# A change to a kernel

A Trainium2 kernel in Tile for eight cores. Each change is traced through the code before it is run; then its result is given, and at the end why.

## The inputs

From the reference program:

~~~python
D_MODEL = 1024
BATCH = 1
SEQ = 1024
DEPTH = 1
HEAD_DIM = 64
BLK = 128
NSA_HEADS = 4
NSA_CMP_LEN = 32
NSA_CMP_STRIDE = 16
NSA_CMP_HIDDEN = 256
NSA_SEL_BLK = 64
NSA_N_SEL = 16
NSA_N_LOCAL = 2
NSA_WINDOW = 512
SWA_HEADS = 8
SWA_KV_HEADS = 2
SWA_WINDOW = 128
SB_HEADS = 4
N_BUCKETS = 32
T5_MAX_DISTANCE = 4096
N_BIAS_HEADS = NSA_HEADS + SWA_HEADS
MIX_WIDTH = (NSA_HEADS + SWA_HEADS + SB_HEADS) * HEAD_DIM
D_FF = ((8 * D_MODEL // 3 + 255) // 256) * 256
IN_SPLITS = (NSA_HEADS * HEAD_DIM,
             HEAD_DIM, HEAD_DIM,
             HEAD_DIM, HEAD_DIM,
             HEAD_DIM, HEAD_DIM,
             3 * NSA_HEADS,
             SWA_HEADS * HEAD_DIM, SWA_KV_HEADS * HEAD_DIM, SWA_KV_HEADS * HEAD_DIM,
             SB_HEADS * HEAD_DIM, SB_HEADS * HEAD_DIM, SB_HEADS * HEAD_DIM)
IN_WIDTH = sum(IN_SPLITS)
RMS_EPS = 1e-6
FORCE_SCORE = 1e6
kernel_name = 'hybrid_nsa_swa_stickbreaking_block'
_drawn_inputs = setup_float32
def setup_float32(seed: int = 0) -> dict:
    key = jax.random.key(0)
    ks = jax.random.split(key, 18)
    nrm = lambda k, shape, sc: jax.random.normal(k, shape, jnp.float32) * sc
    gain = lambda k, shape: 1.0 + 0.05 * jax.random.normal(k, shape, jnp.float32)
    L = NSA_CMP_LEN
    return {
        'x': nrm(ks[0], (BATCH, SEQ, D_MODEL), 1.0),
        'rel_bias': nrm(ks[1], (N_BUCKETS, N_BIAS_HEADS), 0.2),
        'ln_attn_pre': gain(ks[2], (DEPTH, D_MODEL)),
        'w_in': nrm(ks[3], (DEPTH, D_MODEL, IN_WIDTH), D_MODEL ** -0.5),
        'nsa_cmp_pos': nrm(ks[4], (DEPTH, 2, L, HEAD_DIM), 0.2),
        'nsa_phi_w1': nrm(ks[5], (DEPTH, 2, L * HEAD_DIM, NSA_CMP_HIDDEN), (L * HEAD_DIM) ** -0.5),
        'nsa_phi_b1': nrm(ks[6], (DEPTH, 2, NSA_CMP_HIDDEN), 0.02),
        'nsa_phi_w2': nrm(ks[7], (DEPTH, 2, NSA_CMP_HIDDEN, HEAD_DIM), NSA_CMP_HIDDEN ** -0.5),
        'swa_sinks': nrm(ks[8], (DEPTH, SWA_HEADS), 0.5),
        'grp_norm_g': gain(ks[9], (DEPTH, MIX_WIDTH)),
        'w_out': nrm(ks[10], (DEPTH, MIX_WIDTH, D_MODEL), MIX_WIDTH ** -0.5),
        'ln_attn_post': gain(ks[11], (DEPTH, D_MODEL)),
        'ln_ffn_pre': gain(ks[12], (DEPTH, D_MODEL)),
        'ffn_w_gate': nrm(ks[13], (DEPTH, D_MODEL, D_FF), D_MODEL ** -0.5),
        'ffn_w_up': nrm(ks[14], (DEPTH, D_MODEL, D_FF), D_MODEL ** -0.5),
        'ffn_w_down': nrm(ks[15], (DEPTH, D_FF, D_MODEL), D_FF ** -0.5),
        'ln_ffn_post': gain(ks[16], (DEPTH, D_MODEL)),
    }
def setup_float32(seed=0):
    import zlib
    import numpy as np
    out = dict(_drawn_inputs(seed))
    spreads = {}
    factors = {'nsa_phi_b1': 4.82, 'swa_sinks': 7.31}
    for name, (base, spread) in spreads.items():
        noise = np.random.default_rng([zlib.crc32(name.encode()), seed]).standard_normal(out[name].shape)
        drawn = base * np.exp(spread * noise) if base else spread * noise
        out[name] = __import__('jax').numpy.asarray(drawn.astype(out[name].dtype))
    for name, factor in factors.items():
        out[name] = (out[name] * factor).astype(out[name].dtype)
    return out
def setup_inputs():
    return {k: jnp.asarray(v).astype(jnp.bfloat16) for k, v in setup_float32(0).items()}
~~~

## The kernel

This version passes the check below. Parts that the changes do not touch are left out, as marked.

~~~python
import contextlib
import numpy as np
import ml_dtypes
from concourse import mybir
import concourse.bass as bass
from concourse.replica_groups import get_cc_xor_peer_info
BF = mybir.dt.bfloat16
F32 = mybir.dt.float32
I32 = mybir.dt.int32
ACTF = mybir.ActivationFunctionType
ALU = mybir.AluOpType
NEG = -1e30
EPS = 1e-6
E30 = float(np.exp(-30.0))
L_LO = 2.0 ** -60
L_HI = 2.0 ** 60
# ... lines 17 to 67 left out
def kernel(tc, ins, outs):
    nc = tc.nc
    out = outs[0]
    groups = [list(range(8))]
    ET = mybir.EngineType
    oh_d = nc.inline_tensor(_onehot(), name="c_onehot")
# ... lines 74 to 77 left out
    with contextlib.ExitStack() as st:
        cp = st.enter_context(tc.sbuf_pool(name="cp", bufs=1))
        bp = st.enter_context(tc.sbuf_pool(name="bp", bufs=1))
        ap = st.enter_context(tc.sbuf_pool(name="ap", bufs=1))
        sp = st.enter_context(tc.sbuf_pool(name="sp", bufs=3))
        pp = st.enter_context(tc.psum_pool(name="pp", bufs=4))
        po = st.enter_context(tc.psum_pool(name="po", bufs=3))
        pm = st.enter_context(tc.psum_pool(name="pm", bufs=1))
        st.enter_context(tc.manual_schedule(engines={ET.PE, ET.Activation, ET.DVE, ET.SP, ET.Pool}))
        def mm(o, lhsT, rhs, start, stop):
            return nc.tensor.matmul(o, lhsT=lhsT, rhs=rhs, start=start, stop=stop, skip_group_check=True)
        def sbank(name, dt=F32, shape=(128, 512)):
            return pp.tile(list(shape), dt, name=name, tag="s")
        def obank(name):
            return po.tile([128, 512], F32, name=name, tag="o")
        def mbank(name, dt=F32, shape=(128, 512)):
            return pm.tile(list(shape), dt, name=name, tag="m")
        V, A, G = nc.vector, nc.scalar, nc.gpsimd
        A.preload_act_table_set("natural_log_exp_and_others")
        pid = nc.sync.partition_id()
        xk = cp.tile([128, 1024], BF, name="xk")
        nc.sync.dma_start(out=xk[:], in_=ins["x"][0][bass.ds(pid * 128, 128), :])
        cst = cp.tile([128, CW], BF, name="cst")
        nc.sync.dma_start(out=cst[:], in_=cst_d[bass.ds(pid, 1), :, :].squeeze(0))
        ident = cst[:, 0:128]
        tri = cst[:, 128:256]
        nones = cst[:, 256:384]
        perm = cst[:, 384:512]
        sel = cst[:, 512:640]
# ... lines 107 to 118 stand in the diff
        def ldwin(a, b):
# ... lines 120 to 125 stand in the diff
        w1 = cp.tile([128, 16, 64], BF, name="w1")
        posr = cp.tile([16, 128], BF, name="posr")
        b1 = cp.tile([64, 1], BF, name="b1")
        w2 = cp.tile([64, 2, 4, 64], BF, name="w2")
        snk = cp.tile([1, 8], BF, name="snk")
        grow2 = cp.tile([16, 128], BF, name="grow2")
        wo = bp.tile([128, 8, 1024], BF, name="wo", offset=0)
        gpost = cp.tile([128, 1024], BF, name="gpost")
        gfpost = cp.tile([128, 1024], BF, name="gfpost")
        V.tensor_copy(rb[32:36, :], oh[32:36, 2304:2320])
        V.tensor_copy(rb[0:32, 0:4], rb[0:32, 4:8])
        orow = cp.tile([1, 128], BF, name="orow")
        G.memset(orow[:], 1.0)
        vsel = cp.tile([1, 256], BF, name="vsel")
        G.memset(vsel[:], 0.0)
        G.memset(vsel[:, 64:192], 1.0)
        ones = cp.tile([128, 128], BF, name="ones")
        G.memset(ones[:], 1.0)
        QN = cp.tile([128, 2, 4, 128], BF, name="QN")
        QS = cp.tile([128, 2, 4, 128], BF, name="QS")
        QB = cp.tile([128, 4, 128], BF, name="QB")
        for q_ in (QN, QS):
            G.memset(q_[64:128, 0], 0.0)
            G.memset(q_[0:64, 1], 0.0)
        G.memset(QB[64:128, 0::2], 0.0)
        G.memset(QB[0:64, 1::2], 0.0)
        VA = ap.tile([128, 8, 4, 128], BF, name="VA", offset=18432)
        G.memset(VA[:, :, 0:3, 64:128], 1.0)
        G.memset(VA[:, :, 3, 0:64], 1.0)
        VC = cp.tile([64, 128], BF, name="VC")
        G.memset(VC[:], 1.0)
        scr = cp.tile([128, 1024], BF, name="scr")
        def rstd(ss, n, name):
            l = sp.tile([128, 1], F32, name=name + "l", tag="rl")
            A.activation(l[:], ss, ACTF.Ln, bias=EPS, scale=1.0 / n)
            r = sp.tile([128, 1], F32, name=name + "r", tag="rr")
            A.activation(r[:], l[:], ACTF.Exp, scale=-0.5)
            return r
        gcol = cp.tile([128, 24], F32, name="gcol")
        def norm_a(x, name):
            ss = sp.tile([128, 1], F32, name=name + "ss", tag="ss")
            A.activation(scr[:], x[:], ACTF.Square, accum_out=ss[:])
            r = rstd(ss[:], 1024, name)
            h = sp.tile([128, 1024], BF, name=name + "h", tag="hn", bufs=1)
            V.tensor_scalar(out=h[:], in0=x[:], scalar1=r[:], scalar2=None, op0=ALU.mult)
            return h
        def norm_b(h, gofs, name):
            hT = cp.tile([128, 8, 128], BF, name=name + "T", tag="hT", bufs=2)
            t = sbank(name + "tp", BF, (128, 1024))
            for k in range(8):
                nc.tensor.transpose(t[:, k * 128:(k + 1) * 128], h[:, k * 128:(k + 1) * 128], ident)
# ... lines 177 to 182 left out
        nc.tensor.transpose(gps[:], grow[:], ident[0:8, 0:8])
        V.tensor_copy(gcol[:, 0:8], gps[:])
        bA = sbank("bA")
        for q in range(16):
            mm(bA[:, q * 16:q * 16 + 16], oh[:, q * 128:q * 128 + 128], rb[:], q == 0, True)
        for q in range(16):
            mm(bA[0:16, 256 + q * 4:260 + q * 4], oh[:, 2048 + q * 16:2064 + q * 16], rb[:, 0:4], False, True)
# ... lines 190 to 193 left out
        hk = norm_b(hk_, 0, "hk")
# ... lines 195 to 200 left out
        nc.sync.dma_start(out=w1[:], in_=ins["nsa_phi_w1"][0, 0].rearrange("(l p) c -> p l c", p=128))
        nc.sync.dma_start(out=posr[:].rearrange("a (l d) -> a l d", l=2), in_=ins["nsa_cmp_pos"][0, 0].rearrange("(a l) d -> a l d", l=2))
        nc.sync.dma_start(out=b1[:], in_=ins["nsa_phi_b1"][0].rearrange("a c -> c a"))
        TA = cp.tile([128, 128, 8], BF, name="TA")
        TB = cp.tile([128, 32, 8], BF, name="TB")
        TC = cp.tile([63, 128, 4], BF, name="TC")
        nc.sync.dma_start(out=TA[:].rearrange("p c h -> p (c h)"),
                          in_=bass.AP(tensor=ebA_d, offset=113 * 8, ap=[[2048, 8], [8, 16], [1, 1024]]))
        nc.sync.dma_start(out=TB[:].rearrange("p c h -> p (c h)"),
                          in_=bass.AP(tensor=ebB_d, offset=113 * 8, ap=[[2048, 8], [8, 16], [1, 256]]))
        nc.sync.dma_start(out=TC[:].rearrange("p c h -> p (c h)"),
                          in_=bass.AP(tensor=ebC_d, offset=0, ap=[[8, 63], [1, 512]]))
        mineA = cp.tile([128, 640], BF, name="mineA")
        mineB = cp.tile([128, 512], BF, name="mineB")
        ka = sbank("ka")
        for k in range(8):
            mm(ka[:, 0:128], win[:, k, 256:384], hk[:, k, :], k == 0, k == 7)
        for g in range(2):
            for k in range(8):
                mm(ka[64 * g:64 * g + 64, 128:256], win[:, k, 384 + 128 * g:448 + 128 * g], hk[:, k, :], k == 0, k == 7)
        va = sbank("va")
        for k in range(8):
            mm(va[:, 0:128], hk[:, k, :], win[:, k, 384:640].rearrange("p (g c) -> p g c", g=2)[:, :, 64:128], k == 0, k == 7)
        V.tensor_copy(mineA[:, 0:256], ka[:, 0:256])
        for k in range(8):
            mm(va[:, 128:256], hk[:, k, :], win[:, k, 1292:1420], k == 0, k == 7)
        A.copy(mineA[:, 384:640], va[:, 0:256])
        for k in range(8):
            mm(ka[:, 256:384], win[:, k, 1164:1292], hk[:, k, :], k == 0, k == 7)
        evA = V.tensor_copy(mineA[:, 256:384], ka[:, 256:384])
        everyA = ap.tile([128, 8, 640], BF, name="everyA", offset=0)
        with tc.collective(replica_groups=groups, shared_outs=[everyA[:]], sems=1) as cc:
            (recv,) = cc.sems
            cc.remote_dma_broadcast_einops(everyA[:], mineA[:], remote_sem=recv, repeat="R p f -> S p R f")
# ... lines 235 to 243 stand in the diff
        nc.sync.dma_start(out=grow2[0:8, :], in_=ins["ln_ffn_pre"][0].rearrange("(k p) -> k p", p=128))
        gg = ins["grp_norm_g"][0]
        nc.sync.dma_start(out=grow2[8:10, :], in_=gg[0:256].rearrange("(k p) -> k p", p=128))
        nc.sync.dma_start(out=grow2[10:14, :].rearrange("t (g c) -> t g c", g=2),
                          in_=gg[256:768].rearrange("(g t c) -> t g c", g=2, t=4))
        nc.sync.dma_start(out=grow2[14:16, :], in_=gg[768:1024].rearrange("(k p) -> k p", p=128))
        hq_ = norm_a(xq, "hq")
        hq = norm_b(hq_, 0, "hq")
        def qproj(n, c0):
            ps = sbank("qp")
            for t in range(n):
                for k in range(8):
                    mm(ps[:, t * 128:(t + 1) * 128], win[:, k, c0 + 128 * t:c0 + 128 * t + 128], hq[:, k, :], k == 0, k == 7)
            return ps[:, 0:n * 128].rearrange("p (a i) -> p a i", a=n)
        def qcopy(b, o, i):
            if b == 0:
                A.mul(o, i, 0.125)
            else:
                V.tensor_scalar(out=o, in0=i, scalar1=0.125, scalar2=None, op0=ALU.mult)
        ps = qproj(2, 0)
        gl = mbank("gl")
        for k in range(8):
            mm(gl[:, 0:12], hq[:, k, :], win[:, k, 640:652], k == 0, k == 7)
        for b in range(2):
            for par in range(2):
                qcopy(b, QN[64 * b:64 * b + 64, b, par::2, :], ps[64 * par:64 * par + 64, :, :])
        gate = cp.tile([128, 12], F32, name="gate")
        A.activation(gate[:], gl[:, 0:12], ACTF.Exp, scale=-1.0)
        V.tensor_scalar(out=gate[:], in0=gate[:], scalar1=1.0, scalar2=None, op0=ALU.add)
# ... lines 273 to 275 left out
        pps = mbank("pps", BF, (128, 16))
        nc.tensor.transpose(pps[:], posr[:], ident[0:16, 0:16])
        posT = cp.tile([128, 16], BF, name="posT")
        V.tensor_copy(posT[:], pps[:])
        pb = mbank("pb")
# ... lines 281 to 283 left out
        V.tensor_tensor(out=cb[:], in0=pb[0:64, 0:1], in1=b1[:], op=ALU.add)
        ncb = cp.tile([64, 1], F32, name="ncb")
        V.tensor_scalar(out=ncb[:], in0=cb[:], scalar1=-1.0, scalar2=None, op0=ALU.mult)
        Gt = cp.tile([64, 3, 4, 128], BF, name="Gt")
        for x in range(3):
            gb = sbank("gb")
            for h in range(4):
                mm(gb[0:64, 128 * h:128 * h + 128], gateb[:, 4 * x + h:4 * x + h + 1].broadcast_to((128, 64)), ident, True, True)
# ... lines 292 to 303 stand in the diff
            mm(s[:], sel, everyA[:, 4 * hf:4 * hf + 4, 0:128], True, True)
            V.tensor_copy(kvd[0:64, hf * 512 + 1:hf * 512 + 513], s[0:64, :])
            A.copy(kvd[64:128, hf * 512:hf * 512 + 512], s[64:128, :])
        hps = mbank("hps")
        for l in range(16):
            rhs = bass.AP(tensor=kvd[:].tensor, offset=kvd[:].offset + 2 * l + 1, ap=[kvd[:].ap[0], [16, 63]])
            mm(hps[0:64, 0:63], w1[:, l, :], rhs, l == 0, l == 15)
        he = cp.tile([64, 63], F32, name="he")
        A.activation(he[:], hps[0:64, 0:63], ACTF.Exp, bias=ncb[:], scale=-1.0)
        V.tensor_scalar(out=he[:], in0=he[:], scalar1=1.0, scalar2=None, op0=ALU.add)
        V.reciprocal(he[:], he[:])
        hh = cp.tile([64, 64], BF, name="hh")
        G.memset(hh[:], 0.0)
        V.scalar_tensor_tensor(out=hh[:, 0:63], in0=hps[0:64, 0:63], scalar=cb[:], in1=he[:], op0=ALU.add, op1=ALU.mult)
        hall = cp.tile([64, 8, 64], BF, name="hall")
        with tc.collective(replica_groups=groups, shared_outs=[hall[:]], sems=1) as cc:
# ... lines 320 to 350 stand in the diff
        nc.sync.dma_start(out=wo[64:128, 2:6, :], in_=wod[512:768].rearrange("(t p) c -> p t c", p=64))
        nc.sync.dma_start(out=wo[:, 6:8, :], in_=wod[768:1024].rearrange("(k p) c -> p k c", p=128))
        nc.sync.dma_start(out=gpost[:], in_=ins["ln_attn_post"][0:1, :].broadcast_to((128, 1024)))
        nc.sync.dma_start(out=gfpost[:], in_=ins["ln_ffn_post"][0:1, :].broadcast_to((128, 1024)))
        wg = cp.tile([128, 8, FF], BF, name="wg")
        wu = cp.tile([128, 8, FF], BF, name="wu")
        wd = cp.tile([128, NFF, 1024], BF, name="wd")
        wgd = ins["ffn_w_gate"][0].rearrange("(k p) c -> p k c", p=128)
        wud = ins["ffn_w_up"][0].rearrange("(k p) c -> p k c", p=128)
        wdd = ins["ffn_w_down"][0].rearrange("(k p) c -> p k c", p=128)
        for (a, b) in ((0, 512), (512, 1024), (1024, 1408)):
            nc.sync.dma_start(out=wg[:, :, a:b], in_=wgd[:, :, a:b])
# ... lines 363 to 377 stand in the diff
            def fin_a(name, lrow, obase, lbase, o):
                lnl = sp.tile([128, 512], F32, name="lnl", tag="ab", bufs=3)
# ... lines 380 to 399 stand in the diff
                    o = banks[f"sw{g}"]
                    b = 64 * g
                    rl = fin_a(f"sw{g}", 64 - b, b, 64 - b, o)
                    V.tensor_tensor(out=mixT[b:b + 64, 2:6, :].rearrange("p a i -> p (a i)"), in0=o[b:b + 64, :], in1=rl[b:b + 64, :], op=ALU.mult)
            def sub_max(dst, key, h0, nh, lo, hi, rows=128):
                if mr is not None:
                    mm(dst, orow[:, 0:rows], mr[key][:, h0:h0 + nh, lo:hi], False, True)
            units = []
            def band_units(tiles, wmax, t0, kb_, vi, name, key):
                state = {}
                def bias_ap(w):
# ... lines 411 to 417 stand in the diff
                        state[js] = []
                        for x, j in enumerate(js):
                            w = min(wmax, W[j])
                            pv = ps[:, off:off + 4 * w].rearrange("p (h i) -> p h i", h=4)
                            mm(pv, perm, bias_ap(w), x == 0, False)
                            mm(pv, KA(1, j), QN[:, kb_, :, 16 * j:16 * j + w], False, True)
# ... lines 424 to 430 stand in the diff
                        for x, (j, off, w) in enumerate(state[js]):
                            mm(ov[:, :, 16 * j:16 * j + w], VA[:, j, vi, :], p[:, off:off + 4 * w].rearrange("p (h i) -> p h i", h=4),
                               first and x == 0, last)
                    return s0, s1
                n = len(tiles)
                for q, js in enumerate(tiles):
                    units.append(unit(js, q == 0, q == n - 1))
# ... lines 438 to 444 stand in the diff
                    ps = sbank("ss")
                    pv = ps[:].rearrange("p (j g h i) -> p j g h i", j=2, g=2, h=4)
                    mm(ps[:], perm, TB[:].rearrange("p c h -> p h c").unsqueeze(1).broadcast_to((128, 2, 8, 32)), True, False)
                    for jj in range(2):
                        j = 2 * jp + jj
                        w = min(32, 128 - 16 * j)
# ... lines 451 to 457 stand in the diff
                        j = 2 * jp + jj
                        w = min(32, 128 - 16 * j)
                        for g in range(2):
                            mm(banks[f"sw{g}"][:].rearrange("p (h i) -> p h i", h=4)[:, :, 16 * j:16 * j + w],
                               VA[:, j, 2 + g, :], pr[:, jj, g, :, 0:w], False, j == 7)
                return s0, s1
# ... lines 464 to 470 stand in the diff
                        V.tensor_copy(kcT[:], kcp[0:64, 0:64])
                        for q in range(4):
                            mm(kcp[0:63, 64:128], hall[:, 4 + q, 0:63], w2[:, 1, q, :], q == 0, q == 3)
                        V.tensor_copy(VC[0:63, 0:64], kcp[0:63, 64:128])
                    ps = sbank("sc")
# ... lines 476 to 494 stand in the diff
                    units[t - 2][1]()
                if t - 4 in fins:
                    fins[t - 4]()
            ts = cp.tile([64, 4, 128], BF, name="ts")
            V.tensor_tensor(out=ts[:].rearrange("p h i -> p (h i)"), in0=tmps[0][:], in1=tmps[1][:], op=ALU.add)
# ... lines 500 to 510 stand in the diff
        SB = {}
        def sb0(t):
            z = sbank("z")
            off = 0
            ent = []
            for x, j in enumerate(sb_tiles[t]):
                w = W[j]
                zv = z[:, off:off + 4 * w].rearrange("p (h i) -> p h i", h=4)
                for h in range(4):
                    mm(zv[:, h, :], everyB[:, j, 128 * (h // 2):128 * (h // 2) + 128], QB[:, h, 16 * j:128], x == 0 and h == 0, False)
                mm(zv[:, :, 0:16], ident, sbm.unsqueeze(1).broadcast_to((128, 4, 16)), False, True)
                ent.append((j, off, w))
                off += 4 * w
            ab = sp.tile([128, 512], F32, name="ab", tag="ab", bufs=3)
# ... lines 525 to 530 stand in the diff
        def sb1(t):
            z, ent, off, s = SB[t]
            mm(z[:, 0:off], tri, s[:], False, False)
            for (j, o, w) in ent:
                sps.append((j, s[:, o:o + 4 * w].rearrange("p (h i) -> p h i", h=4)))
            for (j, o, w) in ent:
                zv = z[:, o:o + 4 * w].rearrange("p (h i) -> p h i", h=4)
                for (j2, s2) in sps:
                    if j2 > j:
                        mm(zv[:, :, 16 * (j2 - j):w], nones, s2, False, False)
            a = sp.tile([128, 512], BF, name="a", tag="P", bufs=4)
            A.activation(a[:, 0:off], z[:, 0:off], ACTF.Exp)
            SB[t] = (a, ent)
        def sb2(t):
            a, ent = SB[t]
            for (j, o, w) in ent:
                av = a[:, o:o + 4 * w].rearrange("p (h i) -> p h i", h=4)
                for h in range(4):
                    b = 64 * (h % 2)
# ... lines 550 to 612 stand in the diff
        sq = ap.tile([128, 8, 128], BF, name="sq", offset=14336)
        rg = cp.tile([128, 3, 128], F32, name="rg")
        rgb = cp.tile([128, 3, 128], BF, name="rgb")
        mixn = ap.tile([128, 8, 128], BF, name="mixn", offset=16384)
        gsp = mbank("gsp")
        GR = [(0, 2), (2, 6), (6, 8)]
        for g, (a, b) in enumerate(GR):
            V.tensor_tensor(out=sq[:, a:b, :], in0=mixT[:, a:b, :], in1=mixT[:, a:b, :], op=ALU.mult)
            for k in range(a, b):
                mm(gsp[:, 128 * g:128 * g + 128], ones[:], sq[:, k, :], k == a, k == b - 1)
            A.activation(rg[:, g, :], gsp[:, 128 * g:128 * g + 128], ACTF.Ln, bias=EPS, scale=1.0 / (128 * (b - a)))
            A.activation(rgb[:, g, :], rg[:, g, :], ACTF.Exp, scale=-0.5)
        y = [sbank("y0"), sbank("y1")]
        for g, (a, b) in enumerate(GR):
            for k in range(a, b):
                V.scalar_tensor_tensor(out=mixn[:, k, :], in0=mixT[:, k, :], scalar=gcol[:, 16 + k:17 + k],
                                       in1=rgb[:, g, :], op0=ALU.mult, op1=ALU.mult)
                for hf in range(2):
                    mm(y[hf][:], mixn[:, k, :], wo[:, k, 512 * hf:512 * hf + 512], k == 0, k == 7)
        def post(ps2, gt, res, dst, name):
            s2 = sp.tile([128, 2], F32, name=name + "s2", tag="s2")
            for hf in range(2):
                A.activation(scr[:, 512 * hf:512 * hf + 512], ps2[hf][:], ACTF.Square, accum_out=s2[:, hf:hf + 1])
            ss = sp.tile([128, 1], F32, name=name + "ss", tag="ss")
            V.tensor_tensor(out=ss[:], in0=s2[:, 0:1], in1=s2[:, 1:2], op=ALU.add)
            r = rstd(ss[:], 1024, name)
            tmp = ap.tile([128, 1024], F32, name=name + "t", offset=10240)
            for hf in range(2):
                c = slice(512 * hf, 512 * hf + 512)
                V.scalar_tensor_tensor(out=tmp[:, c], in0=ps2[hf][:], scalar=r[:], in1=gt[:, c], op0=ALU.mult, op1=ALU.mult)
                V.tensor_tensor(out=dst[:, c], in0=tmp[:, c], in1=res[:, c], op=ALU.add)
        x1 = ap.tile([128, 1024], F32, name="x1", offset=0)
# ... lines 645 to 647 left out
        A.preload_act_table_set("silu_and_others")
        MASKN = 16
        def swap(dst, src, recv):
            for arm in tc.SwitchCoreId([ET.Pool], n=128):
                pi = get_cc_xor_peer_info(arm.logical, 1)
                assert bin(pi.peer_dma_mask).count("1") == MASKN
                cc.remote_dma(dst[:], src[:], remote_sem=recv, pid=pi.peer_pid, routing_id=pi.peer_routing_id,
                              dma_engine_mask=pi.peer_dma_mask)
            cc.wait_inc(recv, MASKN, acquire=[dst[:]])
        h2p = ap.tile([128, 8, 128], BF, name="h2p", offset=4096)
        fr = ap.tile([128, 1024], BF, name="fr", offset=8192)
        pair_cc = tc.collective(replica_groups=groups, stream="pair", shared_outs=[h2p[:], fr[:]], sems=2)
        cc = pair_cc.__enter__()
        swap(h2p, h2, cc.sems[0])
        actT = cp.tile([128, 2, NFF, 128], BF, name="actT", tag="e1")
        def gate_up(src, s, m0, n):
            g_ = sbank("fg")
            u_ = sbank("fu")
            for (ps, w) in ((g_, wg), (u_, wu)):
                for t in range(n):
                    for k in range(8):
                        mm(ps[:, t * 128:(t + 1) * 128], w[:, k, (m0 + t) * 128:(m0 + t + 1) * 128], src[:, k, :], k == 0, k == 7)
            sl = sp.tile([128, 512], BF, name="sl", tag="P", bufs=4)
            A.activation(sl[:, 0:n * 128], g_[:, 0:n * 128], ACTF.Silu)
            V.tensor_tensor(out=actT[:, s, m0:m0 + n, :].rearrange("p a i -> p (a i)"), in0=u_[:, 0:n * 128], in1=sl[:, 0:n * 128], op=ALU.mult)
# ... lines 673 to 675 left out
        A.preload_act_table_set("natural_log_exp_and_others")
# ... lines 677 to 683 left out
        fs = ap.tile([128, 1024], BF, name="fs", offset=6144)
        A.copy(fs[:, 0:512], fp[0][:])
        V.tensor_copy(fs[:, 512:1024], fp[1][:])
        swap(fr, fs, cc.sems[1])
        pair_cc.__exit__(None, None, None)
        f = down(0, False)
        for hf in range(2):
            mm(f[hf][:], ident, fr[:, 512 * hf:512 * hf + 512], False, True)
        x2 = ap.tile([128, 1024], BF, name="x2", offset=18432)
        post(f, gfpost, x1, x2, "p2")
# ... lines 694 to 699 stand in the diff
~~~

## The check

Each version is built for the chip and then run in the instruction-level simulator with its race detector on. The run must end, and the outputs must be finite and agree with the reference within bounds. A version can fail by a data race, a semaphore race, a deadlock, NaN or inf, wrong values, a read of memory that it has not written, or a refusal by the build. The simulator fills memory that was never written with NaN and refuses most reads of bytes that still belong to an earlier tile. Tile gives a tile its slot at its first write; tiles of one tag take their slots in the order in which the code first writes them, while other ready work may be reordered; a deadlock over slots is found when the kernel is built.

## Change 1, to the kernel above

~~~diff
--- before.py
+++ after.py
@@ -107,12 +107,6 @@
         flip63 = cst[0:63, 640:703]
         sbm = cst[:, 704:720]
         emp = cst[0:1, 720:848]
-        rb = cp.tile([36, 16], BF, name="rb")
-        nc.sync.dma_start(out=rb[0:32, 4:16], in_=ins["rel_bias"][:, :])
-        oh = cp.tile([36, 2320], BF, name="oh", tag="e1")
-        nc.sync.dma_start(out=oh[:], in_=oh_d[bass.ds(pid, 1), :, :].squeeze(0))
-        grow = cp.tile([8, 128], BF, name="grow")
-        nc.sync.dma_start(out=grow[:], in_=ins["ln_attn_pre"][0].rearrange("(k p) -> k p", p=128))
         big = bp.tile([128, 8, 2188], BF, name="win", offset=0)
         win = big
         wr = ins["w_in"][0].rearrange("(k p) c -> p k c", p=128)
@@ -120,6 +114,12 @@
             return nc.sync.dma_start(out=win[:, :, a:b], in_=wr[:, :, a:b])
         ldwin(256, 652)
         ldwin(1164, 1420)
+        rb = cp.tile([36, 16], BF, name="rb")
+        nc.sync.dma_start(out=rb[0:32, 4:16], in_=ins["rel_bias"][:, :])
+        oh = cp.tile([36, 2320], BF, name="oh", tag="e1")
+        nc.sync.dma_start(out=oh[:], in_=oh_d[bass.ds(pid, 1), :, :].squeeze(0))
+        grow = cp.tile([8, 128], BF, name="grow")
+        nc.sync.dma_start(out=grow[:], in_=ins["ln_attn_pre"][0].rearrange("(k p) -> k p", p=128))
         xq = cp.tile([128, 1024], BF, name="xq")
         nc.sync.dma_start(out=xq[:].unsqueeze(1), in_=ins["x"][0].rearrange("(i r) d -> i r d", r=8)[:, bass.ds(pid, 1), :])
         ldwin(0, 256)
@@ -235,9 +235,9 @@
             cc.wait_inc(recv, 16, acquire=[everyA[:]])
         def after(dma, ins_):
             tc.add_manual_dep(dma.ins, ins_.ins.name, mybir.DependencyInfo(mybir.DependencyClass.Sync, mybir.DependencyReason.DATA), reason="behind the exchange")
-        d = ldwin(652, 1164)
+        d = ldwin(1676, 2188)
         after(d, evA)
-        ldwin(1676, 2188)
+        ldwin(652, 1164)
         ldwin(1420, 1676)
         nc.sync.dma_start(out=w2[:], in_=ins["nsa_phi_w2"][0].rearrange("v (q p) d -> p v q d", p=64))
         nc.sync.dma_start(out=snk[:], in_=ins["swa_sinks"][:, :])
@@ -292,12 +292,12 @@
             (A.copy if x % 2 == 0 else V.tensor_copy)(Gt[:, x].rearrange("p h i -> p (h i)"), gb[0:64, :])
         er4 = cp.tile([1, 4, 128], BF, name="er4")
         V.tensor_copy(er4[:], emp.unsqueeze(1).broadcast_to((1, 4, 128)))
-        ps = qproj(4, 652)
-        for b in range(2):
-            for par in range(2):
-                qcopy(b, QS[64 * b:64 * b + 64, b, par::2, :], ps[64 * par:64 * par + 64, 2 * b:2 * b + 2, :])
         def KA(t, j):
             return everyA[:, j, t * 128:(t + 1) * 128]
+        for v, (c, o) in enumerate([(384, 0), (448, 0), (512, 0), (576, 64)]):
+            for j2 in range(2):
+                js = slice(4 * j2, 4 * j2 + 4)
+                G.tensor_copy(VA[:, js, v, o:o + 64], everyA[:, js, c:c + 64])
         kvd = cp.tile([128, 1025], BF, name="kvd")
         for hf in range(2):
             s = sbank("cs")
@@ -320,31 +320,6 @@
             (recv,) = cc.sems
             cc.remote_dma_broadcast_einops(hall[:], hh[:], remote_sem=recv, repeat="R p f -> S p R f")
             cc.wait_inc(recv, 16, acquire=[hall[:]])
-        kb = sbank("kb")
-        for t in range(2):
-            for k in range(8):
-                mm(kb[:, t * 128:t * 128 + 128], win[:, k, 1676 + 128 * t:1804 + 128 * t], hk[:, k, :], k == 0, k == 7)
-        V.tensor_copy(mineB[:, 0:256], kb[:, 0:256])
-        vb = sbank("vb")
-        for k in range(8):
-            mm(vb[:, 0:256], hk[:, k, :], win[:, k, 1932:2188], k == 0, k == 7)
-        V.tensor_copy(mineB[:, 256:512], vb[:, 0:256])
-        everyB = ap.tile([128, 8, 512], BF, name="everyB", offset=10240)
-        with tc.collective(replica_groups=groups, shared_outs=[everyB[:]], sems=1) as cc:
-            (recv,) = cc.sems
-            cc.remote_dma_broadcast_einops(everyB[:], mineB[:], remote_sem=recv, repeat="R p f -> S p R f")
-            cc.wait_inc(recv, 16, acquire=[everyB[:]])
-        ps = qproj(2, 1420)
-        for b in range(2):
-            qcopy(b, QB[64 * b:64 * b + 64, b::2, :], ps[64 * b:64 * b + 64])
-        for j2 in range(2):
-            js = slice(4 * j2, 4 * j2 + 4)
-            for v, (c, o) in enumerate([(384, 0), (448, 0), (512, 0), (576, 64)]):
-                G.tensor_copy(VA[:, js, v, o:o + 64], everyA[:, js, c:c + 64])
-        es = cp.tile([1, 8], F32, name="es")
-        A.activation(es[:], snk[:], ACTF.Exp)
-        esr = cp.tile([1, 8, 128], BF, name="esr")
-        V.tensor_copy(esr[:], es[:].unsqueeze(2).broadcast_to((1, 8, 128)))
         wod = ins["w_out"][0]
         nc.sync.dma_start(out=wo[:, 0:2, :], in_=wod[0:256].rearrange("(k p) c -> p k c", p=128))
         nc.sync.dma_start(out=wo[0:64, 2:6, :], in_=wod[256:512].rearrange("(t p) c -> p t c", p=64))
@@ -363,15 +338,51 @@
             nc.sync.dma_start(out=wu[:, :, a:b], in_=wud[:, :, a:b])
         for (a, b) in ((0, 4), (4, 8), (8, 11)):
             nc.sync.dma_start(out=wd[:, a:b, :], in_=wdd[:, a:b, :])
+        everyB = ap.tile([128, 8, 512], BF, name="everyB", offset=10240)
+        def hook_kv2():
+            kb = sbank("kb")
+            for t in range(2):
+                for k in range(8):
+                    mm(kb[:, t * 128:t * 128 + 128], win[:, k, 1676 + 128 * t:1804 + 128 * t], hk[:, k, :], k == 0, k == 7)
+            V.tensor_copy(mineB[:, 0:256], kb[:, 0:256])
+            vb = sbank("vb")
+            for k in range(8):
+                mm(vb[:, 0:256], hk[:, k, :], win[:, k, 1932:2188], k == 0, k == 7)
+            V.tensor_copy(mineB[:, 256:512], vb[:, 0:256])
+            with tc.collective(replica_groups=groups, shared_outs=[everyB[:]], sems=1) as cc:
+                (recv,) = cc.sems
+                cc.remote_dma_broadcast_einops(everyB[:], mineB[:], remote_sem=recv, repeat="R p f -> S p R f")
+                cc.wait_inc(recv, 16, acquire=[everyB[:]])
+        def hook_qs():
+            ps = qproj(4, 652)
+            for b in range(2):
+                for par in range(2):
+                    qcopy(b, QS[64 * b:64 * b + 64, b, par::2, :], ps[64 * par:64 * par + 64, 2 * b:2 * b + 2, :])
+        def hook_qb():
+            ps = qproj(2, 1420)
+            for b in range(2):
+                qcopy(b, QB[64 * b:64 * b + 64, b::2, :], ps[64 * b:64 * b + 64])
+        es = cp.tile([1, 8], F32, name="es")
+        A.activation(es[:], snk[:], ACTF.Exp)
+        esr = cp.tile([1, 8, 128], BF, name="esr")
+        V.tensor_copy(esr[:], es[:].unsqueeze(2).broadcast_to((1, 8, 128)))
         mixT = cp.tile([128, 8, 128], BF, name="mixT")
         W = [128 - 16 * j for j in range(8)]
-        okc = cp.tile([1, 8], F32, name="okc")
+        okc = cp.tile([1, 512], F32, name="okc")
+        G.memset(okc[:], 1.0)
         kcT = cp.tile([64, 64], BF, name="kcT")
-        def attention(mr, check):
+        def attention(mr=None, mrow=None, hooks=None):
             banks = {}
             tmps = {}
-            nok = [0]
-            def softmax_tile(ps, n, rows=128):
+            def softmax_tile(ps, n, rows=128, parts=()):
+                if mrow is not None:
+                    sc = sp.tile([128, 512], F32, name="sc", tag="ab", bufs=3)
+                    A.copy(sc[0:rows, 0:n], ps[0:rows, 0:n])
+                    red = sp.tile([1, 512], F32, name="red", tag="cl", bufs=1)
+                    G.tensor_reduce(out=red[:, 0:n], in_=sc[0:rows, 0:n], axis=mybir.AxisListType.C, op=ALU.max)
+                    for (dst, off, w) in parts:
+                        V.tensor_tensor(out=dst, in0=dst, in1=red[:, off:off + 4 * w].rearrange("p (h i) -> p h i", h=4)[:, :, 0:dst.shape[2]], op=ALU.max)
+                    return None
                 p = sp.tile([128, 512], BF, name="P", tag="P", bufs=4)
                 A.activation(p[0:rows, 0:n], ps[0:rows, 0:n], ACTF.Exp)
                 return p
@@ -380,20 +391,20 @@
                 rl = sp.tile([128, 512], BF, name="rl", tag="rlx", bufs=2)
                 A.activation(lnl[obase:obase + 64, :], o[lbase:lbase + 64, :], ACTF.Ln)
                 A.activation(rl[obase:obase + 64, :], lnl[obase:obase + 64, :], ACTF.Exp, scale=-1.0)
-                if check:
-                    c = nok[0]
-                    nok[0] += 1
-                    cl = sp.tile([128, 512], F32, name="cl", tag="cl", bufs=1)
-                    V.tensor_scalar(out=cl[0:1, :], in0=o[lbase:lbase + 1, :], scalar1=L_LO, scalar2=L_HI, op0=ALU.max, op1=ALU.min)
-                    V.scalar_tensor_tensor(out=cl[32:33, :], in0=cl[0:1, :], scalar=1.0, in1=o[lbase:lbase + 1, :],
-                                           op0=ALU.mult, op1=ALU.is_equal, accum_out=okc[:, c:c + 1])
+                if mr is None:
+                    lc = sp.tile([1, 512], F32, name="lc", tag="lc", bufs=1)
+                    V.tensor_copy(lc[:], o[lbase:lbase + 1, :])
+                    cl = sp.tile([1, 512], F32, name="cl", tag="cl", bufs=1)
+                    for lim, op in ((L_LO, ALU.is_ge), (L_HI, ALU.is_le)):
+                        G.tensor_scalar(out=cl[:], in0=lc[:], scalar1=lim, scalar2=None, op0=op)
+                        G.tensor_tensor(out=okc[:], in0=okc[:], in1=cl[:], op=ALU.mult)
                 return rl
             def fin_nsa(idx, name):
                 o = banks[name]
                 rl = fin_a(name, 64, 0, 64, o)
                 t = cp.tile([64, 512], BF, name=f"nt{idx}", tag=f"nt{idx}")
                 V.tensor_tensor(out=t[:], in0=o[0:64, :], in1=rl[0:64, :], op=ALU.mult)
-                V.tensor_tensor(out=t[:], in0=t[:], in1=Gt[:, idx].rearrange("p h i -> p (h i)"), op=ALU.mult)
+                G.tensor_tensor(out=t[:], in0=t[:], in1=Gt[:, idx].rearrange("p h i -> p (h i)"), op=ALU.mult)
                 tmps[idx] = t
             def fin_swa():
                 for g in range(2):
@@ -411,7 +422,7 @@
                     return TA[:, 0:w, t0:t0 + 4].rearrange("p c h -> p h c")
                 def unit(js, first, last):
                     def s0():
-                        if first:
+                        if first and mrow is None:
                             banks[name] = obank(name)
                         ps = sbank("sn")
                         off = 0
@@ -424,7 +435,7 @@
                             sub_max(pv, key, 0, 4, 16 * j, 16 * j + w)
                             state[js].append((j, off, w))
                             off += 4 * w
-                        state[(js, "p")] = softmax_tile(ps, off)
+                        state[(js, "p")] = softmax_tile(ps, off, 128, mrow and [(mrow[key][:, :, 16 * j:16 * j + w], o_, w) for (j, o_, w) in state[js]])
                     def s1():
                         p = state[(js, "p")]
                         ov = banks[name][:].rearrange("p (h i) -> p h i", h=4)
@@ -438,7 +449,7 @@
             def swa_unit(jp):
                 st_ = {}
                 def s0():
-                    if jp == 0:
+                    if jp == 0 and mrow is None:
                         for g in range(2):
                             banks[f"sw{g}"] = obank(f"osw{g}")
                             mm(banks[f"sw{g}"][:], vsel[:, 128 * g:128 * g + 128], (esr if mr is None else mr["esr"])[:, 4 * g:4 * g + 4, :], True, False)
@@ -451,7 +462,9 @@
                         for g in range(2):
                             mm(pv[:, jj, g, :, 0:w], KA(2, j), QS[:, g, :, 16 * j:16 * j + w], False, True)
                             sub_max(pv[:, jj, g, :, 0:w], "swa", 4 * g, 4, 16 * j, 16 * j + w)
-                    st_["p"] = softmax_tile(ps, 512)
+                    st_["p"] = softmax_tile(ps, 512, 128, mrow and [
+                        (mrow["swa"][:, 4 * g:4 * g + 4, 16 * (2 * jp + jj):min(128, 16 * (2 * jp + jj) + 32)], 256 * jj + 128 * g, 32)
+                        for jj in range(2) for g in range(2)])
                 def s1():
                     pr = st_["p"][:].rearrange("p (j g h i) -> p j g h i", j=2, g=2, h=4)
                     for jj in range(2):
@@ -464,7 +477,7 @@
             def cmp_unit():
                 st_ = {}
                 def s0():
-                    if mr is None:
+                    if mr is None and mrow is None:
                         kcp = mbank("kcp")
                         for q in range(4):
                             mm(kcp[0:64, 0:64], w2[:, 0, q, :], hall[:, q, :], q == 0, q == 3)
@@ -476,19 +489,25 @@
                     mm(ps[0:63, :], flip63, TC[:].rearrange("p c h -> p h c"), True, False)
                     mm(ps[0:63, :], kcT[:, 0:63], QN[0:64, 0, :, :], False, True)
                     sub_max(ps[0:63, :].rearrange("p (h i) -> p h i", h=4), "cmp", 0, 4, 0, 128, 63)
-                    st_["p"] = softmax_tile(ps, 512, 63)
+                    st_["p"] = softmax_tile(ps, 512, 63, mrow and [(mrow["cmp"][:], 0, 128)])
                 def s1():
                     banks["oc"] = oc = obank("oc")
                     mm(oc[:], vsel[:, 0:128], er4[:].rearrange("p h i -> p (h i)"), True, False)
                     mm(oc[:], VC[0:63, :], st_["p"][0:63, :], False, True)
                 return s0, s1
             band_units([(0,), (1, 7), (2, 6), (3, 5), (4,)], 128, 0, 0, 0, "oslc", "slc")
+            band_units([(0, 5), (1, 6), (2, 7), (3,), (4,)], 80, 4, 1, 1, "owin", "win")
             units.extend(swa_unit(jp) for jp in range(4))
-            band_units([(0, 5), (1, 6), (2, 7), (3,), (4,)], 80, 4, 1, 1, "owin", "win")
             units.append(cmp_unit())
-            fins = {4: lambda: fin_nsa(1, "oslc"), 8: fin_swa, 13: lambda: fin_nsa(2, "owin"), 14: lambda: fin_nsa(0, "oc")}
+            fins = {4: lambda: fin_nsa(1, "oslc"), 9: lambda: fin_nsa(2, "owin"), 13: fin_swa, 14: lambda: fin_nsa(0, "oc")}
             n = len(units)
+            if mrow is not None:
+                for s0, _ in units:
+                    s0()
+                return
             for t in range(n + 5):
+                if hooks and t in hooks:
+                    hooks[t]()
                 if t < n:
                     units[t][0]()
                 if 0 <= t - 2 < n:
@@ -500,11 +519,11 @@
             t2 = tmps[2][:].rearrange("p (h i) -> p h i", h=4)
             for par in range(2):
                 V.tensor_tensor(out=mixT[64 * par:64 * par + 64, 0:2, :], in0=ts[:, par::2, :], in1=t2[:, par::2, :], op=ALU.add)
-        attention(None, True)
+        attention(hooks={5: hook_kv2, 10: hook_qs, 14: hook_qb})
         okm = cp.tile([1, 1], F32, name="okm")
-        V.tensor_reduce(out=okm[:], in_=okc[:, 0:5], op=ALU.min, axis=mybir.AxisListType.X)
+        V.tensor_reduce(out=okm[:], in_=okc[:], op=ALU.min, axis=mybir.AxisListType.X)
         badf = cp.tile([1, 1], I32, name="badf")
-        V.tensor_scalar(out=badf[:], in0=okm[:], scalar1=511.5, scalar2=None, op0=ALU.is_lt)
+        V.tensor_scalar(out=badf[:], in0=okm[:], scalar1=0.5, scalar2=None, op0=ALU.is_lt)
         banks_sb = obank("osb")
         sps = []
         sb_tiles = [(7, 6, 5), (4,), (3,), (2,), (1,), (0,)]
@@ -525,6 +544,9 @@
             V.tensor_scalar(out=ab[:, 0:off], in0=z[:, 0:off], scalar1=30.0, scalar2=None, op0=ALU.min)
             A.activation(ab[:, 0:off], ab[:, 0:off], ACTF.Exp)
             A.activation(ab[:, 0:off], ab[:, 0:off], ACTF.Ln, bias=E30, scale=E30)
+            SB[t] = (z, ent, off, ab)
+        def sb0b(t):
+            z, ent, off, ab = SB[t]
             s = cp.tile([128, off], BF, name=f"spj{t}")
             V.scalar_tensor_tensor(out=s[:], in0=z[:, 0:off], scalar=30.0, in1=ab[:, 0:off], op0=ALU.max, op1=ALU.add)
             SB[t] = (z, ent, off, s)
@@ -550,63 +572,34 @@
                     mm(banks_sb[b:b + 64, 128 * (h // 2) + 16 * j:128 * (h // 2) + 128],
                        everyB[:, j, 256 + 64 * h:320 + 64 * h], av[:, h, :], j == 7 and h < 2, j == 0)
         nt = len(sb_tiles)
-        for t in range(nt + 3):
+        for t in range(nt + 4):
             if t < nt:
                 sb0(t)
             if 0 <= t - 1 < nt:
+                sb0b(t - 1)
                 sb1(t - 1)
             if 0 <= t - 2 < nt:
                 sb2(t - 2)
         V.tensor_copy(mixT[:, 6:8, :].rearrange("p a i -> p (a i)"), banks_sb[:, 0:256])
         bad = nc.values_load(badf[0:1, 0:1], min_val=0, max_val=1)
         with tc.If(bad > 0):
-            idf = cp.tile([128, 128], F32, name="idf", tag="e1")
-            V.tensor_copy(idf[:], ident)
+            mrow = {}
+            for key, heads, off in (("slc", 4, 16384), ("win", 4, 18432), ("swa", 8, 20480), ("cmp", 4, 24576)):
+                mrow[key] = bp.tile([1, heads, 128], F32, name="mrow_" + key, offset=off)
+                V.memset(mrow[key][:], -3e38)
+            attention(mrow=mrow)
+            skf = cp.tile([1, 8, 128], F32, name="skf", tag="e1")
+            V.tensor_copy(skf[:], snk[:].unsqueeze(2).broadcast_to((1, 8, 128)))
+            V.tensor_tensor(out=mrow["swa"][:], in0=mrow["swa"][:], in1=skf[:], op=ALU.max)
+            V.scalar_tensor_tensor(out=mrow["cmp"][:], in0=er4[:], scalar=1.0, in1=mrow["cmp"][:], op0=ALU.is_lt, op1=ALU.mult)
             mr = {}
-            def maxima(key, heads, kt, qap, tap, wmax):
-                row = bp.tile([1, heads, 128], F32, name="mrow" + key, offset=16384)
-                V.memset(row[:], -3e38)
-                for h in range(heads):
-                    for j in range(8):
-                        w = min(wmax, W[j])
-                        ps = sbank("gx")
-                        mm(ps[0:w, 0:128], tap(h, w), perm, True, False)
-                        mm(ps[0:w, 0:128], qap(h, 16 * j, 16 * j + w), kt(j), False, True)
-                        mc = sp.tile([128, 1], F32, name="mc", tag="ss")
-                        V.tensor_reduce(out=mc[0:w, :], in_=ps[0:w, 0:128], op=ALU.max, axis=mybir.AxisListType.X)
-                        pt = mbank("gt")
-                        nc.tensor.transpose(pt[0:1, 0:w], mc[0:w, :], idf[0:w, 0:w])
-                        V.tensor_tensor(out=row[:, h, 16 * j:16 * j + w], in0=row[:, h, 16 * j:16 * j + w], in1=pt[0:1, 0:w], op=ALU.max)
-                return row
-            def negate(key, row, heads):
-                nr = bp.tile([1, heads, 128], BF, name="nr_" + key, offset={"slc": 26624, "win": 27648, "swa": 28672, "cmp": 30720}[key])
-                V.tensor_scalar(out=nr[:], in0=row[:], scalar1=-1.0, scalar2=None, op0=ALU.mult)
-                mr[key] = nr
-            negate("slc", maxima("slc", 4, lambda j: KA(1, j), lambda h, a, b: QN[:, 0, h, a:b], lambda h, w: TA[:, 0:w, h], 128), 4)
-            negate("win", maxima("win", 4, lambda j: KA(1, j), lambda h, a, b: QN[:, 1, h, a:b], lambda h, w: TA[:, 0:w, 4 + h], 80), 4)
-            row = maxima("swa", 8, lambda j: KA(2, j), lambda h, a, b: QS[:, h // 4, h % 4, a:b], lambda h, w: TB[:, 0:w, h], 32)
-            skf = bp.tile([1, 8, 128], F32, name="skf", offset=20480)
-            V.tensor_copy(skf[:], snk[:].unsqueeze(2).broadcast_to((1, 8, 128)))
-            V.tensor_tensor(out=row[:], in0=row[:], in1=skf[:], op=ALU.max)
-            negate("swa", row, 8)
+            for key, heads, off in (("slc", 4, 26624), ("win", 4, 27648), ("swa", 8, 28672), ("cmp", 4, 30720)):
+                mr[key] = bp.tile([1, heads, 128], BF, name="nr_" + key, offset=off)
+                V.tensor_scalar(out=mr[key][:], in0=mrow[key][:], scalar1=-1.0, scalar2=None, op0=ALU.mult)
             V.tensor_tensor(out=skf[:], in0=skf[:], in1=mr["swa"][:], op=ALU.add)
             mr["esr"] = bp.tile([1, 8, 128], BF, name="esr2", offset=31744)
             A.activation(mr["esr"][:], skf[:], ACTF.Exp)
-            row = bp.tile([1, 4, 128], F32, name="mrowc", offset=16384)
-            for h in range(4):
-                ps = sbank("gx")
-                mm(ps[:, 0:63], TC[:, :, h], flip63, True, False)
-                mm(ps[:, 0:63], QN[0:64, 0, h, :], kcT[:, 0:63], False, True)
-                mc = sp.tile([128, 1], F32, name="mc", tag="ss")
-                V.tensor_reduce(out=mc[:], in_=ps[:, 0:63], op=ALU.max, axis=mybir.AxisListType.X)
-                pt = mbank("gt")
-                nc.tensor.transpose(pt[0:1, 0:128], mc[:], idf[:])
-                V.tensor_copy(row[:, h, :], pt[0:1, 0:128])
-            inv = bp.tile([1, 4, 128], F32, name="inv", offset=24576)
-            V.tensor_scalar(out=inv[:], in0=er4[:], scalar1=-1.0, scalar2=1.0, op0=ALU.mult, op1=ALU.add)
-            V.tensor_tensor(out=row[:], in0=row[:], in1=inv[:], op=ALU.mult)
-            negate("cmp", row, 4)
-            attention(mr, False)
+            attention(mr=mr)
         gp2 = mbank("gp2", BF, (128, 16))
         nc.tensor.transpose(gp2[:], grow2[:], ident[0:16, 0:16])
         V.tensor_copy(gcol[:, 8:24], gp2[:])
@@ -694,6 +687,13 @@
         ev2 = bp.tile([128, 8, 1024], BF, name="ev2", offset=16384)
         with tc.collective(replica_groups=groups, shared_outs=[ev2[:]], sems=1) as cc:
             (recv,) = cc.sems
-            cc.remote_dma_broadcast_einops(ev2[:], x2[:], remote_sem=recv, repeat="R p f -> S p R f")
-            cc.wait_inc(recv, 16, acquire=[ev2[:]])
+            for arm in tc.SwitchCoreId([ET.Pool], n=128):
+                base = arm.logical - arm.logical % 8
+                r = arm.logical % 8
+                pi = get_cc_xor_peer_info(arm.logical, r)
+                cc.remote_dma(ev2[:, r, :], x2[:], remote_sem=recv, pid=pi.peer_pid, routing_id=pi.peer_routing_id,
+                              dma_engine_mask=pi.peer_dma_mask)
+                if r == 0:
+                    total = sum(bin(get_cc_xor_peer_info(base + q, q).peer_dma_mask).count("1") for q in range(8))
+                    cc.wait_inc(recv, total, acquire=[ev2[:]])
         nc.sync.dma_start(out=out[0].rearrange("(i r) d -> i r d", r=8), in_=ev2[:])
~~~

### Trace

1. The hunks, in the diff's order.
 - `rb`, `oh` (tag "e1") and `grow` loads move behind `ldwin(1164, 1420)`.
 - `ldwin(1676, 2188)` takes the place behind `evA`; 652..1164 follows it.
 - `qproj(4, 652)` leaves; the `VA` copies on Pool move up.
 - `kb`/`vb`, the `everyB` collective, the QB projection and `es`/`esr` leave their old place.
 - They return as `hook_kv2`, `hook_qs`, `hook_qb`, printed after the `wo`, `wg`, `wu`, `wd` DMAs; `okc` becomes [1, 512].
 - `softmax_tile` gains a `mrow` mode; `fin_a` gets `lc`/`cl` on Pool; one Gt multiply moves to Pool.
 - `win` units come before the `swa` units; `fins` is renumbered.
 - `sb0` is split into `sb0` and `sb0b`.
 - The `If` body uses `mrow_*`, `skf` on tag "e1", and `nr_*`.
 - The final `ev2` broadcast becomes per-core `cc.remote_dma` calls with a wait under `if r == 0`.

2. Moved loads. `rb` and `oh` are first read by `V.tensor_copy(rb[32:36, :], oh[32:36, 2304:2320])`, printed after the new place, and `grow` by a later transpose. The writers still come first in the code.

3. `VA` copies. They read `everyA`, acquired by `cc.wait_inc(recv, 16, acquire=[everyA[:]])` earlier. The four (c, o) pairs times two `js` halves are the old eight copies. Both operands are SBUF and partitions match, so Pool may do them.

4. Does `wo` overwrite `win` before the hooks read it? `win` takes 8*2188*2 = 35008 bytes at offset 0 of bp, and `wo` takes 16384 bytes at offset 0. The `wo` DMAs are now printed ahead of `mm(kb..., win[:, k, 1676...` and both `qproj` calls. A tile's release depends on all its accessors, the hook matmuls among them, so the first write to `wo` has to wait on SP until `hook_qb` has read `win`. Does that close a cycle? Behind it on SP stand `gpost`, `gfpost`, `wg`, `wu`, `wd`. The hooks need `win` (loaded earlier on SP), `hk`, `hq`, and Pool's remote DMA; none comes from those later loads. There is no cycle in the printed lines, only a later weight load.

5. Hook timing. slc units are 0..4, win 5..9, swa 10..13, cmp 14; n = 15. At t=5 `hook_kv2` writes `mineB` and fills `everyB` (ap bytes 10240..18432, between `everyA` and `VA`). Its readers are `sb0` and `sb2`, after `attention`. At t=10 `hook_qs` fills `QS` before `units[10][0]()`, the first swa read. At t=14 `hook_qb` fills `QB` before `sb0`. Pool blocks on the `everyB` wait, but the peers' sends need only PE and DVE work that does not wait on later Pool work.

6. PSUM slots, tag "o", three slots. oslc is first written at t=2 and finished at t=8; owin is first written at t=7 and finished at t=13. sw0 and sw1 are written at t=10: live are owin, sw0, sw1, which is 3. `oc` comes at t=16, after owin's end, again 3. sw ends at t=17 (last `s1` at 15) and `oc` at t=18; the loop runs to t=19. The slots suffice.

7. `fin_a`. `lc` is copied from PSUM by DVE, and Pool then touches only SBUF: `lc`, `cl`, `okc`. `okc` is set to 1 by `G.memset`, multiplied by two 0/1 results for each of five banks, reduced by `min` and compared with 0.5. That agrees with the old flag. All operands sit on partition 0.

8. Space. Growth is 2048 - 32 for `okc` and 2048 for `lc`. The printed tiles add up to about 211 KB of the about 212,800 bytes usable, with some lines left out. The total cannot be formed exactly, so it stays a small risk.

9. Stick-breaking. At t, `sb0(t)` runs, then `sb0b(t-1)`, `sb1(t-1)`, `sb2(t-2)`. Two z banks are live of four, and `ab` has two live of three. `SB[t]` is a 4-tuple in both forms, and `sps` is appended in the old order.

10. The `If` body. `mrow` offsets 16384, 18432, 20480, 24576 with 2048, 2048, 4096, 2048 bytes abut and end at 26624, where `nr_slc` begins; `esr2` ends at 33792, under 35008. For swa j=7 the slice `0:dst.shape[2]` = 16 columns drops the bias-only tail. `kcT` was written in the first pass. The `cmp` row is multiplied by `er4 < 1`, which equals the old `1 - er4`. `G.tensor_reduce` over axis C reads `sc` in SBUF, and partition reduction belongs to Pool.

11. The final exchange. `r = arm.logical % 8`, `pi = get_cc_xor_peer_info(arm.logical, r)`. In `swap`, the second argument 1 names the neighbour, thus the peer is logical xor argument. Core 0: r=0, peer 0. Core 3: 3 xor 3 = 0. Core 7: 7 xor 7 = 0. Every core sends `x2` into slot r of core 0's `ev2`. Core 0's `total` sums the eight senders' mask bits for the same (base+q, q) pairs, so its wait is met exactly when all have landed.

12. What do cores 1..7 hold in `ev2`? Nobody sends to them: slot r is written only at the peer, core 0. They skip `wait_inc`, yet `nc.sync.dma_start(out=out[0]..., in_=ev2[:])` stands outside the arms and runs on every core. It reads bp bytes 16384..32768, whose last writers there were the `win` loads (or, from the `If` body, `mrow_*`, `nr_*` and `esr2`). The removed lines delivered all eight blocks to each core and waited 16 there. No printed line fills these bytes under the name `ev2` on those seven cores.

13. Weighing. The other rearrangements close; the `wo` hold-back and the space are residual risks. The read of `ev2` on seven cores, of bytes left by an earlier tile, is certain on every schedule. Should only core 0's run be held to account, the version could pass, since core 0's gather is complete; if the read went unnoticed, those outputs would be wrong values. The forecast is a refused read at the output DMA.

Verdict before the run: it reads memory that it has not written, or goes out of bounds (chance of passing: 33 in 100).

### Result

The version read memory that it had not written, or went out of bounds.

~~~text
concourse.bass_interp.WorkerFailure: Worker process crashed during simulation: 3 (exit code 1), 4 (exit code 1), 5 (exit code 1), 6 (exit code 1), 7 (exit code 1), 8 (exit code 1)
Worker 3 raised RuntimeError: Attempt to read data for sbuf tensor ev2_2176 (id: 230) accessed memory that's potentially conflicting with
- win_124 (line 110, id: 8)
(The other workers' errors are in this exception's `raised`, and on stderr.)
~~~

## Trying a fix

Step 12 found it: worker 3's read of `ev2_2176` (id 230), on bytes of `win_124` (id 8), is the output DMA on a core that no `cc.remote_dma` fills. Each core needs all eight blocks and their wait, so the one-receiver arms are replaced by the broadcast.

~~~diff
--- before.py
+++ after.py
@@ -688,12 +688,5 @@
         with tc.collective(replica_groups=groups, shared_outs=[ev2[:]], sems=1) as cc:
             (recv,) = cc.sems
-            for arm in tc.SwitchCoreId([ET.Pool], n=128):
-                base = arm.logical - arm.logical % 8
-                r = arm.logical % 8
-                pi = get_cc_xor_peer_info(arm.logical, r)
-                cc.remote_dma(ev2[:, r, :], x2[:], remote_sem=recv, pid=pi.peer_pid, routing_id=pi.peer_routing_id,
-                              dma_engine_mask=pi.peer_dma_mask)
-                if r == 0:
-                    total = sum(bin(get_cc_xor_peer_info(base + q, q).peer_dma_mask).count("1") for q in range(8))
-                    cc.wait_inc(recv, total, acquire=[ev2[:]])
+            cc.remote_dma_broadcast_einops(ev2[:], x2[:], remote_sem=recv, repeat="R p f -> S p R f")
+            cc.wait_inc(recv, 16, acquire=[ev2[:]])
         nc.sync.dma_start(out=out[0].rearrange("(i r) d -> i r d", r=8), in_=ev2[:])
~~~

Each of eight senders adds 2 to every receiver's semaphore, so 16 covers all of `ev2` before the output DMA reads it, on every core. No tile or byte is added. The hooks, the Pool work and the new tile order stay; the run reached its last DMA, so they neither deadlocked nor overran memory. Left over is a wrong value or a race in them that the crash hid, which the trace makes unlikely. Chance of passing: 84 in 100.

The patched version passed the check.

The patch cures the fault: every core's `ev2` is filled and acquired before the output DMA. It gives up the change's one-receiver exchange. The pass covers the other hunks together, as far as the run executed them, none alone, and not on a chip; whether the body of `with tc.If(bad > 0)` ran is not shown. That "the run reached its last DMA" is shown only for worker 3, whose error is printed; the message names workers 3 to 8, six of them, where steps 12 and 13 count seven cores. Why the seventh is not named is not shown. "Each core needs all eight blocks" says too much: the lines show only that each core reads `ev2`. Confining that read to core 0 is another place, if the other `out` tensors are not needed.

## Why change 1 failed

The rule that decides it comes from the checker: most reads of bytes that still belong to an earlier tile are refused, this one among them. Before the change, the broadcast gave every core its own writers, and `acquire=[ev2[:]]` held every core's output DMA for them. A `cc.wait_inc` in one arm only declares a count, so it brings no data to a core to which nobody sends.

On a chip, cores 1 to 7 would copy stale bytes into `out`. Whether that harms depends on whether their `out` is used or shared, which is not printed; not run.

The trace in hindsight. Step 12 decided it, resting on step 11.

Step 5 is false in "Pool blocks on the `everyB` wait": `cc.wait_inc` executes nothing and holds no engine by default; later accesses of `everyB` wait. Its conclusion, that the peers' sends are not held up, stands.

Three slips changed nothing. In step 1, `es`/`esr` do not return in a hook: they return as plain lines after `hook_qb`. In step 2, `V.tensor_copy(rb[32:36, :], ...)` reads `oh` but writes `rb`; `rb` is first read by the next line, `V.tensor_copy(rb[0:32, 0:4], rb[0:32, 4:8])`. In step 7, "All operands sit on partition 0" holds for `lc`, `cl` and `okc` only: the copy into `lc` reads `o[lbase:lbase + 1, :]`, and `lbase` is 64 for four of the five banks.

The patched version differs from the failing one only in the final exchange. Its pass settles the doubts of step 4 (the `wo` loads behind the hooks close no cycle) and step 8 (the allocation fits). The aside in step 13, that only core 0's run might be held to account, is answered by the result: the version failed by a read in worker 3, one of the six workers that crashed. Whether the output values of the other cores are compared is not shown.

To carry over. When an all-to-all broadcast is replaced by sends to fewer cores, list for each core which bytes of the destination tile are received or written there, and check that every later read on that core stays within them.
